# A change to a kernel

A Trainium2 kernel in raw Bass. Each change is traced through the code before it is run; then its result is given, and at the end why.

## The inputs

From the reference program:

~~~python
D_MODEL = 1024
BATCH = 1
SEQ = 256
DEPTH = 1
CHUNK = 128
N_SGU_GROUPS = 8
SGU_WIDTH = D_MODEL
SGU_GROUP_DIM = SGU_WIDTH // N_SGU_GROUPS
N_HEADS = 8
HEAD_DIM = 128
ATTN_WIDTH = N_HEADS * HEAD_DIM
Q_BLOCK = 128
D_FF = -(-8 * D_MODEL // (3 * 256)) * 256
EPS = 1e-6
_IN_SIZES = (SGU_WIDTH, SGU_WIDTH, ATTN_WIDTH, ATTN_WIDTH, ATTN_WIDTH, D_MODEL, D_MODEL, N_HEADS)
IN_WIDTH = sum(_IN_SIZES)
IN_SPLITS = tuple(int(s) for s in np.cumsum(_IN_SIZES)[:-1])
GRID_W = 64
N_MEM = 256
HEAD_DIM_2 = 64
MIX_WIDTH = D_MODEL
POOL_WIDTH = MIX_WIDTH // 4
POOL_WINDOWS = (2, 4, 8, 16)
POOL_GROUP = POOL_WIDTH // len(POOL_WINDOWS)
MLSTM_WIDTH = MIX_WIDTH // 4
MLSTM_HEADS = MLSTM_WIDTH // HEAD_DIM_2
MLSTM_CHUNK = 128
MLSTM_CONV = 5
ATTN_Q_WIDTH = MIX_WIDTH // 2
ATTN_Q_HEADS = ATTN_Q_WIDTH // HEAD_DIM_2
ATTN_KV_HEADS = ATTN_Q_HEADS // 4
ATTN_KV_WIDTH = ATTN_KV_HEADS * HEAD_DIM_2
ROPE_THETA = 10000.0
IN_COLS = sum(IN_SPLITS_2)
CA_HEADS = 4
N_EXPERTS = 16
def setup_inputs(seed=0):
    out = dict(first_inputs(seed))
    for name, value in second_inputs(seed + 1).items():
        if name != "x":
            out[name + "_2"] = value
    return out
def setup_inputs(seed=0):
    import zlib
    import numpy as np
    out = dict(_drawn_inputs(seed))
    spreads = {}
    factors = {'norm_mix_g_2': 2.904,
     'pool_scale_2': 4.181,
     'mlstm_norm_g_2': 6.765,
     'q_norm_g_2': 8.0,
     'k_norm_g_2': 8.0,
     'norm_mem_g_2': 8.0,
     'norm_ffn_g_2': 3.372}
    for name, (base, spread) in spreads.items():
        noise = np.random.default_rng([zlib.crc32(name.encode()), seed]).standard_normal(out[name].shape)
        drawn = base * np.exp(spread * noise) if base else spread * noise
        out[name] = jnp.asarray(drawn.astype(out[name].dtype))
    for name, factor in factors.items():
        out[name] = (out[name] * factor).astype(out[name].dtype)
    return out
~~~

## The kernel

This version passes the check below. Parts that the changes do not touch are left out, as marked.

~~~python
from contextlib import ExitStack
import concourse.bass as bass
from concourse import mybir
F32 = mybir.dt.float32
F32R = mybir.dt.float32r
U8 = mybir.dt.uint8
U32 = mybir.dt.uint32
ACT = mybir.ActivationFunctionType
ALU = mybir.AluOpType
AX = mybir.AxisListType
P = 128
T = 256
D = 1024
KD = 8
# ... lines 15 to 18 left out
EPS = 1e-6
NEG = -1e30
SC = P ** -0.5
U_VA, U_Q, U_K = (0, 2), (4, 8), (6, 10)
U_GB, U_VS, U_GA, U_U, U_OUT, U_CK = 12, 16, 20, 24, 28, 32
U_UP = tuple(34 + 6 * (f // 4) + f % 4 for f in range(16)) + tuple(range(58, 64))
U_DOWN = tuple(38 + 6 * (f // 4) + f % 4 // 2 for f in range(16)) + tuple(64 + i // 2 for i in range(6))
# ... lines 26 to 31 stand in the diff
              (2, 2), (4, 2), (11, 1), (20, 2), (6, 2), (0, 2))
class Signal:
    def __init__(self, sem):
        self.sem, self.count, self.value = sem, 0, {}
    def up(self, *names):
        self.count += 1
        for name in names:
            self.value[name] = self.count
        return self.sem, 1
    def at(self, *names):
        return self.sem, max(self.value.get(name, 0) for name in names)
    def so_far(self):
        return self.sem, self.count
class Count:
# ... lines 46 to 49 left out
    memset = affine_select = max = max_index = match_replace = dma_start = nop = op
# ... lines 51 to 58 left out
def build(nc, ctx, io, out):
# ... lines 60 to 66 left out
    def at(kb):
        return int((kb - 0.5) * 1024)
    def low(kb):
        return int(kb * 1024)
    X = place("X", [P, 2, D], F32, 0)
    CON = place("CON", [P, NCON], F32, low(8))
# ... lines 73 to 144 left out
    HS = place("HS", [P, 2, T], F32, at(190))
# ... lines 146 to 162 left out
    OTH = place("OTH", [P, 4, T], F32R, at(23))
    OTL = place("OTL", [P, 4, T], F32R, at(27))
# ... lines 165 to 170 left out
    AFF = place("AFF", [P, 2, 16], F32, low(10.5))
    COLS = place("COLS", [P, 2, 16], F32, low(10.625))
# ... lines 173 to 181 left out
    ORDER = place("ORDER", [P, 384], F32, at(17))
    CMP = place("CMP", [P, T], F32, at(18.5))
# ... lines 184 to 198 left out
    PB = [ctx.enter_context(nc.psum_tensor(f"PB{i}", [P, 512], F32)) for i in range(8)]
    ident = CON[:, 0:128]
# ... lines 201 to 209 left out
    cols = iter(range(256))
    def small(n=1):
        c = [next(cols) for _ in range(n)]
        return SM[:, c[0]:c[0] + n]
    prod, turn, mixd, moe = (Signal(sem(n)) for n in ("s_product", "s_turned", "s_mixed", "s_expert"))
    hi, act = Signal(sem("s_high")), Signal(sem("s_activated"))
    lo, vec = Signal(sem("s_low")), Signal(sem("s_formed"))
    lop, gps = Signal(sem("s_low_pool")), Signal(sem("s_pooled"))
# ... lines 218 to 232 left out
    halves = [slice(0, 512), slice(512, 1024)]
    tiles = [slice(0, P), slice(P, T)]
    wfv = WFR[:, 0:T].rearrange("p (k c) -> p k c", k=KD)
    gwv = [w[:, :].rearrange("p (k c) -> p k c", k=KD) for w in (GWH, GWL)]
    def row(name, n):
# ... lines 238 to 240 left out
    def half(i):
        return slice(64 * (i % 2), 64 * (i % 2) + 64)
    def raw_in(u):
        return s_w[u % NRAW], 16 * (u // NRAW + (u % NRAW > 1))
    def piece_at(p):
        u, c = p // 4, slice(512 * (p % 4), 512 * (p % 4) + 512)
        return RAW[u % NRAW][:, c], SPH[u % NSPLIT][:, c], SPL[u % NSPLIT][:, c]
    def with_gain(p):
        if p < 16:
            return [(slice(0, 512), GCOL[:, p % 8:p % 8 + 1])]
        if p < GAINED:
            return [(slice(256 * i, 256 * i + 256), GCOL[:, 2 * (p % 4) + i:2 * (p % 4) + i + 1]) for i in range(2)]
        if 4 * U_CQ <= p < 4 * U_CQ + 8:
            return [(slice(0, 512), GMEM[:, p - 4 * U_CQ:p - 4 * U_CQ + 1])]
        return []
    def unit_at(u, nk):
        return (SPH[u % NSPLIT][:, :].rearrange("p (k c) -> p k c", k=nk),
                SPL[u % NSPLIT][:, :].rearrange("p (k c) -> p k c", k=nk))
    ss = {n: [small(), small()] for n in ("x0", "x1", "po0", "po1", "pr0", "pr1", "fo0", "fo1", "mi0", "mi1", "me0", "me1", "ro0", "ro1")}
    rn = {n: small() for n in ss}
    first_act = small()
    fox_small = [[small(2) for _ in range(3)] for _ in range(8)]
    vsum = small(4)
    vn_small = [[small() for _ in range(3)] for _ in range(2)]
    rot_small = [[small(10), small(10)] for _ in range(2)]
    at_small = [[small(4), small(4)] for _ in range(4)]
    sv_small = [small(4) for _ in range(4)]
# ... lines 268 to 274 stand in the diff
        pair = io["wgu"][2 * e + g // 2] if g < 4 else io["wdn"][e]
        return pair[:, 4 * UNIT * (g % 2):4 * UNIT * (g % 2) + 4 * UNIT]
    def chunk_at(n):
        g, q = divmod(n, 4)
        return RING[SLOT_OF[g]][:, UNIT * q:UNIT * q + UNIT]
# ... lines 280 to 293 left out
    def tensor(e):
# ... lines 295 to 300 left out
        def mm3(out_, lh, ll, rh, rl, first, final):
            e.matmul(out_, ll, rh, start=first, stop=False)
            e.matmul(out_, lh, rl, start=False, stop=False)
            return e.matmul(out_, lh, rh, start=False, stop=final)
        def wblock(u, s, bank, ah, al, *names):
            hv, lv = unit_at(u, KD)
            for k in range(KD):
                need_piece(4 * u + k // 2)
                c = slice(s * P, (s + 1) * P)
                i = mm3(PB[bank][:, 0:T], hv[:, k, c], lv[:, k, c], ah[:, k, :], al[:, k, :], k == 0, k == KD - 1)
            i.then_inc(*prod.up(*names, *([("unit", u)] if s == 1 else [])))
        def wide(u, s, bank, *names, rows=XT, high=XTH):
            hv, lv = unit_at(u, KD)
# ... lines 314 to 319 left out
            i.then_inc(*prod.up(*names, *([("unit", u)] if s == 1 else [])))
        def rk(u, k, xk, bank, ah, al, tile, first, final):
            need_piece(4 * u + k)
            hv, lv = unit_at(u, 4)
            x = tiles[tile]
            return mm3(PB[bank][:, :], ah[:, xk, x], al[:, xk, x], hv[:, k, :], lv[:, k, :], first, final)
        def rtile(u, bank, tile, input_at, name, ah=XTH, al=XTL, between=None):
            for j in range(2):
# ... lines 328 to 330 left out
                if j == 0:
                    if tile == 1:
                        i.then_inc(*prod.up(("unit", u)))
                    if between:
                        between()
            i.then_inc(*prod.up(name, *([("unit", u + 1)] if tile == 1 else [])))
        def turn_tile(src, tile, banks, waits, frees, name):
            for j in range(2):
                e.wait_ge(*waits[j])
                if frees:
                    e.wait_ge(*frees[j])
                for k in range(4 * j, 4 * j + 4):
                    i = e.transpose(PB[banks[j]][:, (k % 4) * P:(k % 4 + 1) * P], src[:, tile, k * P:(k + 1) * P], ident)
                i.then_inc(*turn.up((name, tile, j)))
        e.wait_ge(*gps.at("warm"))
        for _ in range(13):
# ... lines 347 to 353 left out
        for half_ in range(2):
            for j in range(2):
                for k, t in [(k, t) for k in range(4) for t in range(2)]:
# ... lines 357 to 359 left out
                    if k == 3 and (j or t):
                        i.then_inc(*prod.up(*([("va", half_, t)] if j else []), *([("unit", U_VA[half_] + j)] if t else [])))
# ... lines 362 to 378 left out
        def fox_turn(h):
# ... lines 380 to 384 left out
            i.then_inc(*turn.up(("fox", h)))
# ... lines 386 to 481 left out
        def ffn_down(f, t, *names):
            u, kk, x = U_DOWN[f], f % 2, tiles[t]
            hv, lv = unit_at(u, 4)
# ... lines 485 to 609 left out
        def memory_values(q):
            c, t = divmod(q, 2)
            u = U_CV + c
            hv, lv = unit_at(u, KD)
# ... lines 614 to 637 left out
        def out2(t, n, ks):
            for k in ks:
# ... lines 640 to 645 left out
                if k == 7:
                    i.then_inc(*prod.up(("out2", t, n), *([("unit", u)] if t else [])))
                elif k == 3 and t:
                    i.then_inc(*prod.up(("unit", u)))
# ... lines 650 to 660 left out
        for b in range(2):
            for t in range(2):
                i = e.transpose(PB[b][:, tiles[t]], HS[:, t, b * P:(b + 1) * P], ident)
            i.then_inc(*turn.up(("hs", b)))
# ... lines 665 to 668 left out
        turn_tile(X, 0, (0, 1), [vec.at(("add", 0, j)) for j in range(2)], [vec.at(("ct", 6 + j)) for j in range(2)], "cross")
        out2(1, 1, range(2, 8))
        QB, TB, SB = (4, 6), (5, 7), ((0, 1), (2, 3))
        def ca_turn_query(t):
# ... lines 673 to 676 left out
            i.then_inc(*turn.up(("ca_q", t)))
# ... lines 678 to 684 left out
        def ca_turn(t):
            for j in range(2):
# ... lines 687 to 691 left out
                i.then_inc(*turn.up(("ca_p", t, j)))
# ... lines 693 to 698 left out
        def ca_query(t, ks):
            for k in ks:
# ... lines 701 to 703 left out
                if k == 7:
                    i.then_inc(*prod.up(("ca_q", t), *([("unit", U_CQ + 1)] if t else [])))
                elif k == 3 and t:
                    i.then_inc(*prod.up(("unit", U_CQ)))
        def ca_out(t, n, ks):
            u = U_CO + n
            for k in ks:
                if n == k == 0:
                    e.wait_ge(*vec.at(("ca_o", t)))
                i = rk(u, k, k, SB[t][n], OTH, OTL, t, k == 0, k == 3)
                if k == 3:
                    i.then_inc(*prod.up(("ca_out", t, n), *([("unit", u)] if t else [])))
        e.wait_ge(*act.at(("attn_pt", 3, 0)))
        ca_query(0, range(4))
        turn_tile(X, 1, (2, 3), [vec.at(("add", 1, j)) for j in range(2)], [vec.at(("add", 0, n)) for n in range(2)], "cross")
# ... lines 719 to 729 left out
        ca_out(0, 0, range(4))
        ca_out(0, 1, (0,))
        ca_turn(1)
        ca_out(0, 1, (1,))
        ca_values(1)
        ca_out(0, 1, (2, 3))
        def keep_busy(b, n):
            for _ in range(n):
                e.matmul(PB[b][:, 0:P], ident, ident, start=True, stop=True)
        def router_parts(t):
            for k in range(KD):
                if k == 0:
                    e.wait_ge(*(vec.at(("ht", t))))
                elif k == 4:
                    e.wait_ge(*(act.at(("ht", t))))
                c = k % 4
                i = e.matmul(PB[4 + t][32 * c:32 * c + 32, 0:P], RWG[:, k, :], HT[:, k, tiles[t]], start=k < 4, stop=k >= 4)
            i.then_inc(*mixd.up(("parts", t)))
# ... lines 748 to 763 stand in the diff
                e.wait_ge(*vec.at(("res", 1, 0)))
# ... lines 765 to 771 stand in the diff
            else:
                e.wait_ge(*gps.at(("places", q)))
            if q > 1:
                e.wait_ge(*vec.at(("sel", q - 2)))
            e.matmul(PB[5 + 2 * (q % 2)][:, 0:P], ONER[:, :], BD[:, q, :, :].rearrange("p e c -> p (e c)"),
# ... lines 777 to 782 left out
        def gather_first(k):
# ... lines 784 to 786 left out
            for t in range(2):
                i = e.matmul(PB[b][:, 0:32], X[:, t, k * P:(k + 1) * P], SEL0[:, t, :], start=t == 0, stop=t == 1)
            i.then_inc(*moe.up(("first", k)))
        def gather(x):
            e.wait_ge(*(vec.at(("y", x - 2, 2)) if x > 1 else vec.at("cols")))
            for k in range(KD):
                for t in range(2):
                    i = e.matmul(PB[3][:, 32 * k:32 * k + 32], X[:, t, k * P:(k + 1) * P], SEL[:, t, 32 * x:32 * x + 32], start=t == 0, stop=t == 1)
            i.then_inc(*moe.up(("gather", x)))
        def expert_in(x, k):
            if x == 0:
                e.wait_ge(*act.at(("xs", 0, k)))
            elif k == 0:
                e.wait_ge(*vec.at(("xs", x)))
# ... lines 801 to 807 stand in the diff
                i.then_inc(*moe.up(("chunk", x, n)))
                if x == 0 and n == 0:
                    gather_first(1)
        def expert_hidden(x):
            if x == 15:
                e.wait_ge(*act.at(("gf", 1)))
                keep_busy(3, 5)
            e.wait_ge(*vec.at(("sgm", x)))
            e.wait_ge(*(vec.at("sel0") if x == 0 else act.at(("gf", 0)) if x == 15 else vec.at(("y", x - 1, 3))))
            for j in range(4):
                i = e.transpose(PB[2][:, j * P:(j + 1) * P], SG[:, j * P:(j + 1) * P], ident)
            i.then_inc(*turn.up(("sg", x)))
# ... lines 820 to 839 left out
        def combine(x, m):
            g, c = GT[x % 2], slice(T * (m % 2), T * (m % 2) + T)
            late = x == 15 and m >= 2
            banks = [t if late and m == 3 else 4 + 2 * t + m // 2 for t in range(2)]
            for t, b in enumerate(banks):
                if x == 0 and m % 2 == 0:
                    e.wait_ge(*(vec.at(("index", 0)) if b == 4 else vec.at(("sel", 2)) if b == 5 else act.at(("xs", 0, 7)) if b == 6 else vec.at(("sel", 3))))
                    e.matmul(PB[b][:, :], ident, X[:, t, T * m:T * m + 512], start=True, stop=False)
# ... lines 848 to 868 left out
        i.then_inc(*moe.up("cols"))
        gather(1)
        for x in range(16):
            if x:
                expert_in(x, 0)
                combine(x - 1, 3)
                for k in range(1, KD):
# ... lines 876 to 878 left out
                    if x == 15:
                        if k == 5:
                            e.wait_ge(*gps.at("ones"))
                            e.wait_ge(s_gf, 16)
                            for i in range(2):
                                e.matmul(PB[2 + i][:, :], ONES[:, :], FROW[:, halves[i]], start=True, stop=True).then_inc(*moe.up(("gf", i)))
# ... lines 885 to 905 left out
    def scalar(e):
        done = [0]
        def high(n):
            for _ in range(n):
# ... lines 910 to 917 left out
                elif q == 0:
                    e.wait_ge(*raw_in(u))
                    if u >= NSPLIT:
                        e.wait_ge(*prod.at(("unit", u - NSPLIT)))
                if p == 4 * U_CQ:
                    e.wait_ge(s_gmem, 16)
                src, h, _ = piece_at(p)
# ... lines 925 to 929 left out
        def squares_in(t, h, name, at_):
            e.wait_ge(*at_)
            e.activation(XN[:, t, halves[h]], X[:, t, halves[h]], ACT.Square, scale=1.0 / 32, accum_out=ss[name][h]).then_inc(*act.up((name, h)))
# ... lines 933 to 1001 left out
        def joined(dst, bank, name, scale=1.0):
# ... lines 1003 to 1024 left out
        def fox_scores(h):
            i = h % 2
            nm, rs, _ = fox_small[h]
# ... lines 1028 to 1059 left out
        for h in range(2):
            high(8)
            for t in range(2):
                e.wait_ge(*prod.at(("vs", h, t)))
                e.activation(XN[:, t, halves[h]], PB[2 - 2 * h + t][:, :], ACT.Gelu_apprx_tanh,
                             accum_out=vsum[:, 2 * t + h:2 * t + h + 1]).then_inc(*act.up(("vs", t, h)))
        for t in range(2):
            nmu, ms, _ = vn_small[t]
# ... lines 1068 to 1218 left out
        def taps(b):
# ... lines 1220 to 1222 left out
            e.activation(CO[:, b, :], CI[:, b, 0:T], ACT.Copy, scale=CW[:, b, 0:1]).then_inc(*act.up(("tap", b, 0)))
            for j in range(1, 5):
                if b == 3:
                    e.wait_ge(*gps.at(("tap", 1, j)))
                e.activation(TAP[j - 1][:, :], CI[:, b, j:j + T], ACT.Copy, scale=CW[:, b, j:j + 1]).then_inc(*act.up(("tap", b, j)))
        def attn_scores(i):
            nm, rs = at_small[i]
            e.wait_ge(*vec.at(("attn_m", i)))
            if i > 1:
                e.wait_ge(*turn.at(("attn", i - 2, 1)))
            for j in range(2):
                for t in range(2):
                    n = 2 * j + t
                    e.activation(SP_[2 * (i % 2) + j][:, t * T:t * T + T], PB[2 + 2 * (i % 2) + j][:, t * T:t * T + T], ACT.Exp, scale=0.125,
                                 bias=nm[:, n:n + 1], accum_out=rs[:, n:n + 1]).then_inc(*act.up(("attn_e", i, n)))
# ... lines 1238 to 1242 left out
        def attn_turn(i):
            for j in range(2):
                e.wait_ge(*turn.at(("attn", i, j)))
# ... lines 1246 to 1253 left out
        for pr, bank in ((0, 1), (1, 0)):
# ... lines 1255 to 1260 left out
        for pr in range(2):
            e.activation(CTH[:, pr, :], PB[1][:, T * pr:T * pr + T], ACT.Copy, scale=PSC[:, pr:pr + 1]).then_inc(*act.up(("ct", pr)))
# ... lines 1263 to 1268 left out
        for b in (1, 3):
            e.wait_ge(*gps.at(("tap", b, 4)))
            e.activation(QK[:, b, :], CO[:, b, :], ACT.Tanh, scale=0.5).then_inc(*act.up(("qk", b)))
# ... lines 1272 to 1291 left out
        e.activation(HQ[:, :, :], HS[:, :, :], ACT.Square).then_inc(*act.up("hq"))
# ... lines 1293 to 1299 left out
        def cross_squares(t):
            for h in range(2):
# ... lines 1302 to 1304 left out
                e.activation(XJ[:, :], X[:, t, halves[h]], ACT.Square, scale=1.0 / 32, accum_out=ss[f"me{t}"][h]).then_inc(*act.up((f"me{t}", h)))
# ... lines 1306 to 1308 left out
        for j in range(2):
            high_turned(1, j, 2 + j, XQH, turn.at(("cross", 1, j)), "xq")
        high(2)
        QB, TB, SB = (4, 6), (5, 7), ((0, 1), (2, 3))
        def ca_query(t):
            e.wait_ge(*prod.at(("ca_q", t)))
            e.wait_ge(*gps.at(("r", f"me{t}")))
            e.activation(QR[:, :, tiles[t]], PB[QB[t]][:, :].rearrange("p (h c) -> p h c", h=4), ACT.Copy, scale=rn[f"me{t}"]).then_inc(*act.up(("ca_q", t)))
        def ca_turn_query(t):
            e.wait_ge(*turn.at(("ca_q", t)))
            e.activation(CQ[:, :, tiles[t]], PB[TB[t]][:, :].rearrange("p (h c) -> p h c", h=4), ACT.Copy).then_inc(*act.up(("ca_qt", t)))
        def ca_scores(t):
            nm, rs = ca_small[t]
            for j in range(2):
                e.wait_ge(*vec.at(("ca_m", t, j)))
                for h in (2 * j, 2 * j + 1):
                    e.activation(CP[:, 2 * h:2 * h + 2, tiles[t]], PB[SB[t][j]][:, (h % 2) * T:(h % 2) * T + T].rearrange("p (s c) -> p s c", s=2),
                                 ACT.Exp, scale=SC, bias=nm[:, h:h + 1], accum_out=rs[:, h:h + 1]).then_inc(*act.up(("ca_e", t, h)))
        def ca_turn(t):
            for j in range(2):
                e.wait_ge(*turn.at(("ca_p", t, j)))
                e.activation(CPT[:, t, 2 * j:2 * j + 2, :], PB[SB[t][j]][:, :].rearrange("p (h c) -> p h c", h=2), ACT.Copy).then_inc(*act.up(("ca_pt", t, j)))
        def ca_values(t):
            e.wait_ge(*mixd.at(("ca_v", t)))
            e.activation(OTH[:, :, tiles[t]], PB[QB[t]][:, :].rearrange("p (h c) -> p h c", h=4), ACT.Copy).then_inc(*act.up(("ca_o", t)))
# ... lines 1334 to 1337 left out
        ca_scores(0)
        ca_query(1)
        ca_turn(0)
        ca_turn_query(1)
        ca_values(0)
# ... lines 1343 to 1356 stand in the diff
            e.activation(LP[t][:, :], PB[4 + t][:, 0:P], ACT.Copy).then_inc(*act.up(("parts", t)))
# ... lines 1358 to 1370 stand in the diff
            e.activation(XS[0][:, k, :], PB[3 + 3 * (k % 2)][:, 0:32], ACT.Copy, scale=RG[:, k:k + 1]).then_inc(*act.up(("xs", 0, k)))
        def expert_hidden(x):
            e.wait_ge(*moe.at(("chunk", x, 15)))
            if x:
                e.wait_ge(*turn.at(("sg", x - 1)))
            e.activation(SG[:, :], PB[0][:, :], ACT.Silu).then_inc(*act.up(("sg", x)))
            e.wait_ge(*turn.at(("sg", x)))
# ... lines 1378 to 1380 left out
        def expert_out(x, m):
# ... lines 1382 to 1386 left out
            if (x, m) == (0, 0):
                e.wait_ge(*vec.at("cols"))
            e.activation(YH[m % 2][:, :], PB[3 - m % 2][:, 0:T], ACT.Copy, scale=COLS[:, 1, x:x + 1]).then_inc(*act.up(("y", x, m)))
# ... lines 1390 to 1394 left out
        for x in range(16):
# ... lines 1396 to 1398 left out
            if x == 15:
                e.wait_ge(*moe.at(("chunk", 15, 11)))
                for i in range(2):
                    e.wait_ge(*moe.at(("gf", i)))
                    e.activation(GF[:, halves[i]], PB[2 + i][:, :], ACT.Copy).then_inc(*act.up(("gf", i)))
# ... lines 1404 to 1406 left out
        def part_squares(t, m, at_, before):
            c = slice(0, 512) if m == 1 else slice(0, T)
            e.wait_ge(*at_)
            e.wait_ge(*before)
            e.activation(SG[:, c], PB[4 + 2 * t + m // 2][:, c], ACT.Square, scale=1.0 / 32, accum_out=MS3[:, t, m - 1:m]).then_inc(*act.up(("part", t, m)))
# ... lines 1412 to 1418 left out
        e.wait_ge(*act.at(("part", 1, 2)))
        e.activation(SG[:, 0:T], PB[0][:, T:2 * T], ACT.Square, scale=1.0 / 32, accum_out=MS3[:, 0, 2:3]).then_inc(*act.up(("part", 0, 3)))
        e.wait_ge(*gps.at("r_all"))
        e.activation(YG[:, 0, 0:512], YG[:, 0, 0:512], ACT.Copy, scale=r_all[:, 0:1]).then_inc(*act.up("out"))
        e.wait_ge(*act.at("out"))
        e.dma_start(out[0:P, 0:512], YG[:, 0, 0:512]).then_inc(s_out, 16)
    def vector(e):
# ... lines 1426 to 1440 left out
        def low_turned(t, j, bank, h, l, name):
            ps = PB[bank][:, :].rearrange("p (k c) -> p k c", k=4)
            e.wait_ge(*act.at((name, t, j)))
            e.tensor_tensor(l[:, 4 * j:4 * j + 4, tiles[t]], ps, h[:, 4 * j:4 * j + 4, tiles[t]].bitcast(F32), ALU.subtract).then_inc(*vec.up((name, t, j)))
        def mean_square(name, *at_):
            m = ss[name]
            for a in at_:
                e.wait_ge(*a)
            e.scalar_tensor_tensor(out=m[0], in0=m[0], scalar=EPS, in1=m[1], op0=ALU.add, op1=ALU.add).then_inc(*vec.up(("ms", name)))
        def prenorm(t, name, g, gain_value, out_name):
# ... lines 1451 to 1454 left out
            for h in range(2):
                c = halves[h]
                e.scalar_tensor_tensor(out=XN[:, t, c], in0=X[:, t, c], scalar=rn[name], in1=G[g][:, c], op0=ALU.mult, op1=ALU.mult).then_inc(*vec.up((out_name, t, h)))
        def postnorm(t, name, g, gain_value, out_name):
            if t == 0:
                e.wait_ge(s_g[g], gain_value)
            for h in range(2):
                e.wait_ge(*act.at((name, h)))
                e.tensor_tensor(XN[:, t, halves[h]], PB[4 + 2 * t + h][:, :], G[g][:, halves[h]], ALU.mult).then_inc(*vec.up())
            mean_square(name)
            e.wait_ge(*gps.at(("r", name)))
            for h in range(2):
                c = halves[h]
                e.scalar_tensor_tensor(out=X[:, t, c], in0=XN[:, t, c], scalar=rn[name], in1=X[:, t, c], op0=ALU.mult, op1=ALU.add).then_inc(*vec.up((out_name, t, h)))
        def low_block(k):
            e.wait_ge(*act.at(("xr", k)))
            e.tensor_tensor(XRL[:, k, :].rearrange("p (t c) -> p t c", t=2), XR[:, k // 2, :, k % 2, :],
                            XRH[:, k, :].rearrange("p (t c) -> p t c", t=2).bitcast(F32), ALU.subtract).then_inc(*vec.up(("xr", k)))
        def low_pair(pr):
            e.wait_ge(*act.at(("xr", 2 * pr)))
            e.tensor_tensor(XRL[:, 2 * pr:2 * pr + 2, :].rearrange("p k (t c) -> p k t c", t=2), XR[:, pr, :, :, :].rearrange("p t k c -> p k t c"),
                            XRH[:, 2 * pr:2 * pr + 2, :].rearrange("p k (t c) -> p k t c", t=2).bitcast(F32),
                            ALU.subtract).then_inc(*vec.up(("xr", 2 * pr), ("xr", 2 * pr + 1)))
# ... lines 1478 to 1503 left out
        def joined(dst, bank, name, scale=1.0):
# ... lines 1505 to 1523 left out
        def fox_scores(h):
            i, S = h % 2, PB[4 + h % 2]
            nm, rs, ri = fox_small[h]
# ... lines 1527 to 1573 left out
        for t in range(2):
            nmu, ms, r = vn_small[t]
# ... lines 1576 to 1635 left out
            e.tensor_tensor(g[:, :], g[:, :], PB[b0][:, 0:T], ALU.add).then_inc(*vec.up(("up", f, 0)))
            e.wait_ge(*act.at(("up", f, 1)))
            e.tensor_tensor(v[:, :], v[:, :], PB[b0 + 1][:, 0:T], ALU.add).then_inc(*vec.up(("up", f, 1)))
# ... lines 1639 to 1666 left out
        def rotary_squares(t):
            ms, _ = rot_small[t]
# ... lines 1669 to 1672 left out
        def rotary(t):
            _, r = rot_small[t]
# ... lines 1675 to 1733 left out
        def attn_scores(i):
            nm, _ = at_small[i]
# ... lines 1736 to 1740 left out
        def attn_norm(i):
            _, rs = at_small[i]
# ... lines 1743 to 1772 left out
        def scan_values(h):
# ... lines 1774 to 1781 left out
            e.wait_ge(*vec.so_far())
            e.tensor_tensor(rv, ov[:, :, :, 64], rv, ALU.max).then_inc(*vec.up())
            e.wait_ge(*vec.so_far())
            e.reciprocal(rd, rd).then_inc(*vec.up())
            e.wait_ge(*vec.so_far())
            e.tensor_tensor(HN[:, :, :], PB[1][:, 0:260].rearrange("p (c e) -> p c e", c=4)[:, :, 0:64],
                            rd.unsqueeze(2).to_broadcast([P, 4, 64]), ALU.mult).then_inc(*vec.up(("hn", h)))
            e.wait_ge(*vec.so_far())
# ... lines 1790 to 1795 left out
        for pr in range(2):
            e.scalar_tensor_tensor(out=CTL[:, pr, :], in0=PB[1][:, T * pr:T * pr + T], scalar=PSC[:, pr:pr + 1], in1=CTH[:, pr, :].bitcast(F32),
                                   op0=ALU.mult, op1=ALU.subtract).then_inc(*vec.up(("ct", pr)))
# ... lines 1799 to 1824 left out
        ms, r = hs_small
        hv = HS[:, :, :].rearrange("p t (h c) -> p (t h) c", c=64)
        e.wait_ge(*act.at("hq"))
        e.tensor_reduce(ms, HQ[:, :, :].rearrange("p t (h c) -> p (t h) c", c=64), AX.X, ALU.add).then_inc(*vec.up())
        e.wait_ge(*vec.so_far())
        e.tensor_scalar(ms, ms, 4.0 / 64, 4 * EPS, op0=ALU.mult, op1=ALU.add).then_inc(*vec.up("hs_ms"))
        low(4)
        e.wait_ge(*gps.at("hs"))
        e.tensor_tensor(hv, hv, r.unsqueeze(2).to_broadcast([P, 8, 64]), ALU.mult).then_inc(*vec.up())
        e.wait_ge(*vec.so_far())
# ... lines 1835 to 1839 left out
        def add_tile(t, bank, kind, name, ns=range(2)):
            for n in ns:
                e.wait_ge(*prod.at((kind, t, n)))
                e.tensor_tensor(X[:, t, halves[n]], X[:, t, halves[n]], PB[bank + n][:, :], ALU.add).then_inc(*vec.up((name, t, n)))
        add_tile(0, 2, "out2", "add")
# ... lines 1845 to 1847 left out
        add_tile(1, 6, "out2", "add")
        mean_square("me0", act.at(("me0", 1)))
# ... lines 1850 to 1853 left out
        mean_square("me1", act.at(("me1", 1)))
        QB, SB = (4, 6), ((0, 1), (2, 3))
        def ca_scores(t):
            nm, rs = ca_small[t]
            for j in range(2):
                c = nm[:, 2 * j:2 * j + 2]
                e.wait_ge(*mixd.at(("ca_s", t, j)))
                e.tensor_reduce(c, PB[SB[t][j]][:, :].rearrange("p (h s) -> p h s", h=2), AX.X, ALU.max).then_inc(*vec.up())
                e.wait_ge(*vec.so_far())
                e.tensor_scalar(c, c, -SC, None, op0=ALU.mult).then_inc(*vec.up(("ca_m", t, j)))
            for j in range(2):
                r = rs[:, 2 * j:2 * j + 2]
                e.wait_ge(*act.at(("ca_e", t, 2 * j + 1)))
                e.reciprocal(r, r).then_inc(*vec.up())
                e.wait_ge(*vec.so_far())
                for h in (2 * j, 2 * j + 1):
                    a = CP[:, 2 * h:2 * h + 2, tiles[t]]
                    e.tensor_scalar(a, a, rs[:, h:h + 1], None, op0=ALU.mult).then_inc(*vec.up(("ca_p", t, h)))
        def ca_values(t):
            e.wait_ge(*act.at(("ca_o", t)))
            e.tensor_tensor(OTL[:, :, tiles[t]], PB[QB[t]][:, :].rearrange("p (h c) -> p h c", h=4), OTH[:, :, tiles[t]].bitcast(F32), ALU.subtract).then_inc(*vec.up(("ca_o", t)))
        ca_scores(0)
        ca_values(0)
        ca_scores(1)
        add_tile(0, 0, "ca_out", "res", (0,))
        ca_values(1)
        add_tile(0, 0, "ca_out", "res", (1,))
# ... lines 1881 to 1921 stand in the diff
            w = e.tensor_scalar(SEL0[:, t, :], COUNT, rank[:, t:t + 1], rn[f"ro{t}"], op0=ALU.is_equal, op1=ALU.mult)
        w.then_inc(*vec.up("sel0"))
        tables = [PB[4][0:16, 0:T], AFT[0][:, :], AFT[1][:, :], AFT[0][:, :]]
        e.wait_ge(*turn.at(("aff", 1)))
        for q in range(4):
            s8 = slice(8 * q, 8 * q + 8)
# ... lines 1928 to 1930 left out
            e.wait_ge(*vec.so_far())
# ... lines 1932 to 1936 left out
        e.wait_ge(*vec.so_far())
        e.tensor_tensor(BD[:, 3, :, :], IDXF[:, s8].unsqueeze(1).to_broadcast([16, 16, 8]),
                        ident[0:16, 0:16].unsqueeze(2).to_broadcast([16, 16, 8]), ALU.mult).then_inc(*vec.up(("places", 3)))
        for q in range(4):
            place_of = PB[5 + 2 * (q % 2)][:, 0:P].rearrange("p (e c) -> p e c", e=16)
            e.wait_ge(*mixd.at(("places", q)))
            for t in range(2):
                dst = SEL[:, t, :].rearrange("p (e c) -> p e c", e=16)[:, :, 8 * q:8 * q + 8]
                w = e.tensor_scalar(dst, place_of, PIOTA[:, t:t + 1], rn[f"ro{t}"], op0=ALU.is_equal, op1=ALU.mult)
# ... lines 1946 to 1950 left out
        def expert_hidden(x):
            e.wait_ge(*act.at(("sg", x)))
            e.tensor_tensor(SG[:, :], SG[:, :], PB[1][:, :], ALU.mult).then_inc(*vec.up(("sgm", x)))
            if x == 0:
                e.wait_ge(s_iota, 32)
                e.wait_ge(*vec.at("cols"))
            if x > 1:
                e.wait_ge(*moe.at(("comb", x - 2, 3, 1)))
            e.tensor_scalar(GT[x % 2][:, :], IOTA[:, :], COLS[:, 0, x:x + 1], None, op0=ALU.is_equal).then_inc(*vec.up(("gt", x)))
        def expert_out(x, m):
            e.wait_ge(*act.at(("y", x, m)))
# ... lines 1962 to 1968 stand in the diff
                gather(x + 1)
            expert_hidden(x)
            for m in range(4):
                expert_out(x, m)
        e.wait_ge(*act.at(("gf", 1)))
# ... lines 1974 to 1979 left out
        def scaled(t, m):
            c = slice(0, 512) if m == 1 else slice(512, 768)
            if t == 0:
                e.wait_ge(*act.at(("part", t, m)))
# ... lines 1984 to 1994 left out
        e.wait_ge(*vec.so_far())
        e.tensor_tensor_reduce(XL[:, 1, 0:T], SQ[:, :], SQ[:, :], 1.0 / D, 0.0, ALU.mult, ALU.add, MS3[:, 1, 2:3]).then_inc(*vec.up())
        e.wait_ge(*act.at(("part", 0, 3)))
        e.wait_ge(*gps.at("eps"))
        e.wait_ge(*vec.so_far())
        e.tensor_reduce(total, MS3[:, :, :], AX.X, ALU.add).then_inc(*vec.up("total"))
# ... lines 2001 to 2003 left out
        e.wait_ge(*vec.so_far())
        for i, (t, h) in enumerate(((0, 1), (1, 1), (1, 0))):
            y = YG[:, t, halves[h]]
            e.tensor_scalar(y, y, r_all[:, t:t + 1], None, op0=ALU.mult).then_inc(*vec.up(("out", i)))
    def gpsimd(e):
# ... lines 2009 to 2013 left out
        def low(*pieces):
            for p in pieces:
                src, h, l = piece_at(p)
                e.wait_ge(hi.sem, p + 1)
                e.tensor_tensor(l, src, h.bitcast(F32), ALU.subtract).then_inc(*lop.up())
# ... lines 2019 to 2032 left out
        e.affine_select(out=WT[:, :, :], in_=WT[:, :, :], compare_op=ALU.is_ge, fill=0.0, base=0, pattern=[[0, 8], [1, P]],
# ... lines 2034 to 2052 left out
        def attn_norm(i):
            _, rs = at_small[i]
            e.wait_ge(*vec.at(("attn_r", i)))
            for n in range(4):
                a = SP_[2 * (i % 2) + n // 2][:, n % 2 * T:n % 2 * T + T]
                w = e.tensor_scalar(a, a, rs[:, n:n + 1], None, op0=ALU.mult)
# ... lines 2059 to 2063 left out
        power(hs_small[1], hs_small[0], vec.at("hs_ms"), "hs")
        norm_power("me0")
        norm_power("me1")
        e.wait_ge(*turn.at(("hs", 1)))
        e.memset(RWG[:, :, 16:32], 0.0)
        e.tensor_tensor(RWG[:, :, 0:16], RW[:, :, :], RG[:, :].unsqueeze(2).to_broadcast([P, KD, 16]), ALU.mult).then_inc(*gps.up("rwg"))
# ... lines 2070 to 2078 stand in the diff
            e.wait_ge(*vec.at(("index", q)))
            e.tensor_copy(IDXF[:, s8], IDXU[:, s8]).then_inc(*gps.up(("index", q)))
            e.wait_ge(*gps.at(("index", q)))
            e.tensor_tensor(BD[:, q, :, :], IDXF[:, s8].unsqueeze(1).to_broadcast([16, 16, 8]),
                            ident[0:16, 0:16].unsqueeze(2).to_broadcast([16, 16, 8]), ALU.mult).then_inc(*gps.up(("places", q)))
        e.wait_ge(*vec.at(("places", 3)))
# ... lines 2085 to 2089 left out
        e.memset(MS3[:, :, 3:4], EPS).then_inc(*gps.up("eps"))
        power(r_all, total, vec.at("total"), "r_all")
    def sync(e):
        for t in range(2):
            c = slice(512 * t, 512 * t + 512)
# ... lines 2095 to 2098 left out
        for i in range(2):
            c = slice(1024 * i, 1024 * i + 1024)
            e.dma_start(RAW[1][:, c], io["wst"][1][:, c]).then_inc(s_next[i], 16)
        e.dma_start(RAW[2][:, :], io["wst"][2]).then_inc(s_w[2], 16)
        for t in range(2):
            e.dma_start(X[:, t, :], io["x"][t * P:(t + 1) * P, :]).then_inc(s_x[t], 16)
# ... lines 2105 to 2112 left out
        def fill(first):
            n = dict(FIRST_FILL)[first]
            slot, q = divmod(first, 4)
            c = slice(UNIT * q, UNIT * (q + n))
            e.dma_start(RING[slot][:, c], weights_of(0, SLOT_OF.index(slot))[:, c]).then_inc(s_fill[first], 16)
        for u in range(3, NU):
            unit_split(u - NRAW)
            e.dma_start(RAW[u % NRAW][:, :], io["wst"][u]).then_inc(s_w[u % NRAW], 16)
            if u == NU - 5:
                e.wait_ge(*prod.at(("unit", U_CV + 1)))
# ... lines 2123 to 2125 left out
            elif u == NU - 4:
                e.wait_ge(*mixd.at(("scan_v", 3)))
                fill(14)
                e.wait_ge(*turn.at(("attn", 3, 1)))
# ... lines 2130 to 2133 left out
            elif u == NU - 2:
                e.wait_ge(*turn.at(("hs", 1)))
# ... lines 2136 to 2139 left out
        e.wait_ge(*prod.at(("unit", NU - 5)))
# ... lines 2141 to 2146 left out
        e.wait_ge(*prod.at(("unit", NU - 4)))
        fill(2)
        e.wait_ge(*prod.at(("unit", NU - 3)))
# ... lines 2150 to 2152 left out
        e.wait_ge(*prod.at(("unit", NU - 2)))
        fill(6)
        e.wait_ge(*prod.at(("unit", NU - 1)))
        fill(0)
        def part(x, g, q, n, s):
# ... lines 2158 to 2187 left out
        for i, (t, h) in enumerate(((0, 1), (1, 1), (1, 0))):
            e.wait_ge(*vec.at(("out", i)))
            e.dma_start(out[t * P:(t + 1) * P, halves[h]], YG[:, t, halves[h]]).then_inc(s_out, 16)
# ... lines 2191 to 2202 left out
def lay_out(inputs):
# ... lines 2204 to 2217 left out
        both = np.stack([c, s]).astype(f32).reshape(2, 2, P, 64)
# ... lines 2219 to 2241 left out
    def gu_chunk(j):
        cols = [m[:, P * f:P * f + P] for f in (2 * j, 2 * j + 1) for m in (wg, wu)]
        return w_chunk(np.concatenate(cols, axis=1))
# ... lines 2245 to 2253 left out
    order = [h for b in range(4) for h in (b, 4 + b)]
# ... lines 2255 to 2338 left out
~~~

## The check

Each version is built for the chip and then run in the instruction-level simulator with its race detector on. The run must end, and the outputs must be finite and agree with the reference within bounds. A version can fail by a data race, a semaphore race, a deadlock, NaN or inf, wrong values, a read of memory that it has not written, or a refusal by the build. The simulator fills memory that was never written with NaN and refuses most reads of bytes that still belong to an earlier tile.

## Change 1, to the kernel above

~~~diff
--- before.py
+++ after.py
@@ -26,6 +26,7 @@
 U_AQ, U_AB, U_CONV, U_POOL, U_CV, U_OUT2, U_CQ, U_CO, NU = 67, 69, 71, 73, 75, 77, 81, 83, 85
 POOL_PIECES = ()
 GAINED = 24
+GROWN = 2.0 ** 64
 HIGH_FFN = (4, 4, 4, 4, 12, 4, 4, 4, 12, 4, 4, 4, 12, 5, 5, 5, 13, 5, 5, 5, 5, 5)
 SLOT_OF = (4, 5, 2, 3, 0, 1)
 FIRST_FILL = ((16, 2), (13, 1), (14, 1), (18, 1), (15, 1), (19, 1), (22, 2), (12, 1), (10, 1), (8, 1), (9, 1),
@@ -268,7 +269,7 @@
     hs_small = [small(8), small(8)]
     ca_small = [[small(4), small(4)] for _ in range(2)]
     af_small = [[small(), small()] for _ in range(2)]
-    rank_parts, rank = small(4), small(2)
+    rank, ss_last = small(2), small()
     MS3 = small(8).rearrange("p (t i) -> p t i", t=2)
     total, r_all = small(2), small(2)
     def weights_of(e, g):
@@ -748,16 +749,28 @@
         def router_logits(t):
             e.wait_ge(*act.at(("parts", t)))
             e.matmul(PB[4 + t][:, 0:16], LP[t][:, :], PICK, start=True, stop=True).then_inc(*mixd.up(("logits", t)))
+        def ca_out_last(n):
+            u, c = U_CO + 1, slice(T * n, T * n + T)
+            hv, lv = unit_at(u, 4)
+            for k in range(4):
+                i = mm3(PB[3][:, c], OTH[:, k, P:T], OTL[:, k, P:T], hv[:, k, c], lv[:, k, c], k == 0, k == 3)
+            i.then_inc(*prod.up(("ca_out", 1, 1 + n), *([("unit", u)] if n else [])))
+        def turn_last(part, blocks):
+            e.wait_ge(*vec.at(("res", 1, part)))
+            for k in blocks:
+                i = e.transpose(PB[6 + k // 4][:, (k % 4) * P:(k % 4 + 1) * P], X[:, 1, k * P:(k + 1) * P], ident)
+            i.then_inc(*turn.up(("route", 1, part)))
         ca_out(1, 0, range(4))
+        ca_out_last(0)
         turn_tile(X, 0, (4, 5), [vec.at(("res", 0, j)) for j in range(2)], None, "route")
-        ca_out(1, 1, range(2))
+        ca_out_last(1)
+        turn_last(0, range(4))
+        turn_last(1, (4, 5))
+        turn_last(2, (6, 7))
         e.wait_ge(*gps.at("rwg"))
         router_parts(0)
-        ca_out(1, 1, (2, 3))
+        router_parts(1)
         router_logits(0)
-        turn_tile(X, 1, (6, 7), [vec.at(("res", 1, j)) for j in range(2)], None, "route")
-        e.wait_ge(*act.at(("ht", 0)))
-        router_parts(1)
         router_logits(1)
         for t in range(2):
             if t == 0:
@@ -765,7 +778,7 @@
             e.wait_ge(*vec.at(("aff", t)))
             e.matmul(PB[2][:, tiles[t]], AFF[:, t, 0:1].to_broadcast([P, P]), ident, start=True, stop=True).then_inc(*mixd.up(("row", t)))
             e.transpose(PB[4][0:16, tiles[t]], AFF[:, t, :], ident).then_inc(*turn.up(("aff", t)))
-            keep_busy(7, 9 if t else 4)
+            keep_busy(7, 6 if t else 2)
         def places(q):
             if q == 3:
                 e.wait_ge(*vec.at(("places", q)))
@@ -801,7 +814,7 @@
             for b in range(2):
                 n = 2 * k + b
                 if k == 0:
-                    e.wait_ge(*(act.at(("sq", 1, b)) if x == 0 else vec.at(("sgm", x - 1)) if b else act.at(("sg", x - 1))))
+                    e.wait_ge(*(act.at(("sq", 1, 2 * b)) if x == 0 else vec.at(("sgm", x - 1)) if b else act.at(("sg", x - 1))))
                 need_chunk(chunk_in(x, n))
                 for c in range(4):
                     i = e.matmul(PB[b][32 * c:32 * c + 32, :], XS[x % 2][:, k, :], chunk_at(n)[:, 512 * c:512 * c + 512], start=k == 0, stop=k == KD - 1)
@@ -1343,14 +1356,15 @@
         ca_scores(1)
         ca_turn(1)
         ca_values(1)
-        def squares(t):
-            for h in range(2):
-                e.wait_ge(*vec.at(("res", t, h)))
-                if t:
-                    e.wait_ge(*act.at(("sq", 0, h)))
-                e.activation(PB[h][:, :], X[:, t, halves[h]], ACT.Square, scale=1.0 / 32, accum_out=ss[f"ro{t}"][h]).then_inc(*act.up(("sq", t, h)))
+        def squares(t, h):
+            e.wait_ge(*vec.at(("res", t, h)))
+            if t:
+                e.wait_ge(*act.at(("sq", 0, min(h, 1))))
+            c = halves[h] if t == 0 or h == 0 else slice(256 * h + 256, 256 * h + 512)
+            bank = PB[0][:, :] if h == 0 else PB[1][:, 0:c.stop - c.start] if h == 1 else PB[1][:, T:512]
+            e.activation(bank, X[:, t, c], ACT.Square, scale=1.0 / 32, accum_out=ss_last if h == 2 else ss[f"ro{t}"][h]).then_inc(*act.up(("sq", t, h)))
         def router_turned(t):
-            e.wait_ge(*turn.at(("route", t, 1)))
+            e.wait_ge(*turn.at(("route", t, 1 + t)))
             e.activation(HT[:, 4:8, tiles[t]], PB[5 + 2 * t][:, :].rearrange("p (k c) -> p k c", k=4), ACT.Copy).then_inc(*act.up(("ht", t)))
         def router_parts(t):
             e.wait_ge(*mixd.at(("parts", t)))
@@ -1358,13 +1372,16 @@
         def affinities(t):
             e.wait_ge(*vec.at(("aff_m", t)))
             e.activation(AFF[:, t, :], PB[4 + t][:, 0:16], ACT.Exp, bias=af_small[t][0], scale=rn[f"ro{t}"], accum_out=af_small[t][1]).then_inc(*act.up(("aff", t)))
-        squares(0)
+        for h in range(2):
+            squares(0, h)
+        squares(1, 0)
         router_turned(0)
+        squares(1, 1)
+        squares(1, 2)
+        router_turned(1)
         router_parts(0)
-        squares(1)
-        router_turned(1)
+        router_parts(1)
         affinities(0)
-        router_parts(1)
         affinities(1)
         def gather_first(k):
             e.wait_ge(*moe.at(("first", k)))
@@ -1881,41 +1898,45 @@
         def router_turned(t):
             e.wait_ge(*turn.at(("route", t, 0)))
             e.tensor_copy(HT[:, 0:4, tiles[t]], PB[4 + 2 * t][:, :].rearrange("p (k c) -> p k c", k=4)).then_inc(*vec.up(("ht", t)))
-        def counted(t, n, how, among, part_):
-            e.scalar_tensor_tensor(out=CMP[:, 0:n], in0=PB[2][:, 0:n], scalar=AFF[:, t, 0:1], in1=among, op0=how, op1=ALU.mult,
-                                   accum_out=rank_parts[:, part_:part_ + 1]).then_inc(*vec.up())
-        def affinities(t):
-            nmx, rs = af_small[t]
+        def counted(t):
+            e.scalar_tensor_tensor(out=CMP[:, :], in0=PB[2][:, 0:T], scalar=AFF[:, t, 0:1], in1=ORDER[:, P - P * t:384 - P * t],
+                                   op0=ALU.subtract, op1=ALU.is_gt, accum_out=rank[:, t:t + 1]).then_inc(*vec.up())
+        def logit_max(t):
+            nmx, _ = af_small[t]
             e.wait_ge(*mixd.at(("logits", t)))
             e.tensor_reduce(nmx, PB[4 + t][:, 0:16], AX.X, ALU.max).then_inc(*vec.up())
             e.wait_ge(*gps.at(("r", f"ro{t}")))
             e.wait_ge(*vec.so_far())
             e.tensor_scalar(nmx, nmx, rn[f"ro{t}"], -1.0, op0=ALU.mult, op1=ALU.mult).then_inc(*vec.up(("aff_m", t)))
-            if t:
-                e.wait_ge(*mixd.at(("row", 0)))
-                e.wait_ge(*gps.at("order"))
-                counted(0, P, ALU.is_equal, ORDER[:, 256:384], 1)
+        def affinities(t):
+            _, rs = af_small[t]
             e.wait_ge(*act.at(("aff", t)))
             e.reciprocal(rs, rs).then_inc(*vec.up())
             e.wait_ge(*vec.so_far())
-            e.tensor_scalar(AFF[:, t, :], AFF[:, t, :], rs, None, op0=ALU.mult).then_inc(*vec.up(("aff", t)))
+            e.tensor_scalar(AFF[:, t, :], AFF[:, t, :], rs, GROWN, op0=ALU.mult, op1=ALU.mult).then_inc(*vec.up(("aff", t)))
+        mean_square("ro0", act.at(("sq", 0, 1)))
+        add_tile(1, 2, "ca_out", "res", (0,))
         router_turned(0)
-        mean_square("ro0", act.at(("sq", 0, 1)))
-        add_tile(1, 2, "ca_out", "res")
+        e.wait_ge(*prod.at(("ca_out", 1, 1)))
+        e.tensor_tensor(X[:, 1, 512:768], X[:, 1, 512:768], PB[3][:, 0:T], ALU.add).then_inc(*vec.up(("res", 1, 1)))
+        first_parts = ss["ro1"][0]
+        e.wait_ge(*act.at(("sq", 1, 1)))
+        e.scalar_tensor_tensor(out=first_parts, in0=first_parts, scalar=EPS, in1=ss["ro1"][1], op0=ALU.add, op1=ALU.add).then_inc(*vec.up("ro1_parts"))
+        e.wait_ge(*prod.at(("ca_out", 1, 2)))
+        e.tensor_tensor(X[:, 1, 768:1024], X[:, 1, 768:1024], PB[3][:, T:512], ALU.add).then_inc(*vec.up(("res", 1, 2)))
         router_turned(1)
-        mean_square("ro1", act.at(("sq", 1, 1)))
+        e.wait_ge(*act.at(("sq", 1, 2)))
+        e.wait_ge(*vec.at("ro1_parts"))
+        e.tensor_tensor(first_parts, first_parts, ss_last, ALU.add).then_inc(*vec.up(("ms", "ro1")))
+        logit_max(0)
+        logit_max(1)
         affinities(0)
         affinities(1)
         e.wait_ge(*mixd.at(("row", 1)))
+        e.wait_ge(*gps.at("order"))
+        counted(0)
         e.wait_ge(*vec.so_far())
-        counted(0, T, ALU.is_gt, ORDER[:, 0:256], 0)
-        e.wait_ge(*vec.so_far())
-        counted(1, T, ALU.is_gt, ORDER[:, 0:256], 2)
-        e.wait_ge(*vec.so_far())
-        counted(1, T, ALU.is_equal, ORDER[:, 128:384], 3)
-        parts = rank_parts.rearrange("p (t w) -> p t w", t=2)
-        e.wait_ge(*vec.so_far())
-        e.tensor_tensor(rank, parts[:, :, 0], parts[:, :, 1], ALU.add).then_inc(*vec.up())
+        counted(1)
         e.wait_ge(s_iota, 16)
         e.wait_ge(*vec.so_far())
         for t in range(2):
@@ -1962,7 +1983,8 @@
             e.scalar_tensor_tensor(out=YL[m % 2][:, :], in0=PB[3 - m % 2][:, 0:T], scalar=COLS[:, 1, x:x + 1], in1=YH[m % 2][:, :].bitcast(F32),
                                    op0=ALU.mult, op1=ALU.subtract).then_inc(*vec.up(("y", x, m)))
         e.wait_ge(*moe.at("cols"))
-        e.tensor_copy(COLS[:, :, :], PB[3][:, 0:32].rearrange("p (j e) -> p j e", j=2)).then_inc(*vec.up("cols"))
+        e.tensor_copy(COLS[:, 0, :], PB[3][:, 0:16])
+        e.tensor_scalar(COLS[:, 1, :], PB[3][:, 16:32], 1.0 / GROWN, None, op0=ALU.mult).then_inc(*vec.up("cols"))
         gather(1)
         for x in range(15):
             if x:
@@ -2070,9 +2092,10 @@
         norm_power("ro0")
         norm_power("ro1")
         e.wait_ge(*mixd.at(("parts", 1)))
-        e.memset(ORDER[:, :], 1.0).then_inc(*gps.up("ones_order"))
+        e.memset(ORDER[:, 0:256], -1.0 / GROWN)
+        e.memset(ORDER[:, 256:384], 0.0).then_inc(*gps.up("ones_order"))
         e.wait_ge(*gps.at("ones_order"))
-        e.affine_select(out=ORDER[:, 256:384], in_=ORDER[:, 256:384], compare_op=ALU.is_ge, fill=0.0, base=-1, pattern=[[-1, P]],
+        e.affine_select(out=ORDER[:, 128:256], in_=ORDER[:, 128:256], compare_op=ALU.is_ge, fill=0.0, base=-1, pattern=[[-1, P]],
                         channel_multiplier=1).then_inc(*gps.up("order"))
         for q in range(3):
             s8 = slice(8 * q, 8 * q + 8)
~~~

### Trace

1. The hunks, in order.
 - Constants: `GROWN = 2.0 ** 64` is new. In `small`, `rank_parts` goes and `ss_last` comes.
 - Tensor: `ca_out(1, 1, …)` becomes `ca_out_last(0)` and `ca_out_last(1)` on PB[3] columns 0:256 and 256:512. X tile 1 is turned by three `turn_last` calls into PB[6] and PB[7]. The `router_parts` and `router_logits` calls are reordered, and the `keep_busy` counts fall.
 - Tensor: the first expert waits on `("sq", 1, 2 * b)`.
 - Scalar: `squares(t, h)` splits tile 1 in three, on PB[0] and both halves of PB[1]; the call order changes.
 - Vector: `counted` becomes one instruction per tile, `affinities` is split in two, and tile 1's residual add is split at columns 512, 768 and 1024.
 - Vector: COLS is written in two instructions. GpSimd: ORDER is refilled.

2. Small columns. Before, 4 + 2; now 2 + 1. The total shrinks, so space is no issue.

3. `ca_out_last` weights and inputs. It has no `need_piece`. Could unit U_CO+1 = 84 be unsplit? `ca_out(0, 1, (0,))`, `(1,)` and `(2, 3)` ran earlier on the same queue, and each goes through `rk`, whose `need_piece(4 * u + k)` covers k = 0..3. OTH and OTL for tile 1 come under `vec.at(("ca_o", 1))`, taken in `ca_out(1, 0, …)` at n == k == 0. PB[3]'s old contents were read by the scalar `ca_turn(1)` before `ca_values(1)`, so before that value. Closed.

4. `ca_out_last` accumulation. n=0: 12 matmuls into columns 0:256, the first with `start`. n=1: 12 into columns 256:512. Does the second start damage the first half? The Trainium skill's PSUM page says `first_mm` clears bits over the bank and leaves data alone. The n=0 group is already complete, so its sums stand. Values are right.

5. PB[3] in time. Tensor order: `ca_out_last(0)`, which raises `("ca_out", 1, 1)`; `turn_tile(X, 0, (4, 5), …)`, which waits on `("res", 0, 0)` and `("res", 0, 1)`; then `ca_out_last(1)`, whose body has no wait; then `turn_last(0, …)`, waiting on `("res", 1, 0)`.
 Vector order: `add_tile(1, 2, "ca_out", "res", (0,))` on PB[2]; `router_turned(0)`, waiting on turn `("route", 0, 0)`; then `e.wait_ge(*prod.at(("ca_out", 1, 1)))` and `e.tensor_tensor(X[:, 1, 512:768], …, PB[3][:, 0:T], ALU.add)`.
 Does anything keep this read apart from the n=1 writes? The read's prod value is raised before the n=1 matmuls issue, so it need not follow them. Its other constraint, `("route", 0, 0)`, is raised halfway through `turn_tile`, still before n=1. In the other direction, the tensor queue's waits before n=1 are on `res` of tile 0, which vector raised long before the read. No edge either way.

6. Does that matter when the columns differ? The bank is one: PB[3] is [128, 512] fp32 = 2048 bytes, exactly one bank, all four quadrants on both sides. The PSUM page says a TensorE write and a VectorE access to the same bank × quadrant collide even at disjoint columns, that hardware does not arbitrate, and that a colliding read returns wrong data. In time: after `("route", 0, 0)` vector copies 512 columns of PB[4], then reads PB[3]; meanwhile the tensor engine does four more transposes and twelve matmuls. Overlap is likely. The old code waited for the whole bank: `add_tile(1, 2, "ca_out", "res")` took `("ca_out", 1, 1)` raised at k == 3, after the last write. The kernel elsewhere steers clear of this shape: `combine` moves late m == 3 to banks 0 and 1 while `part_squares` reads the half for m == 2. This is a real unordered bank conflict.

7. The second half: `prod.at(("ca_out", 1, 2))` follows the last n=1 matmul, and no later PB[3] write appears before `gather_first`/`gather`, downstream of `sel0`. Closed.

8. `turn_last`. PB[6] was read by `ca_values(1)` on vector, which precedes `res` of tile 1 in that queue. PB[7]'s reader, the scalar `ca_turn_query(1)`, precedes the score chain that leads to `ca_o` of tile 1. k = 0..3 go to PB[6], 4, 5 and 6, 7 to PB[7]; X columns 512:768 and 768:1024 match parts 1 and 2. Scalar's `router_turned(1)` waits on `("route", 1, 2)`, the last. Closed.

9. `squares`. (1,0) takes columns 0:512 on PB[0]; (1,1) takes 512:768 on PB[1] 0:256; (1,2) takes 768:1024 on PB[1] 256:512, all on scalar. Vector sums `first_parts` + EPS + part 1 after `("sq", 1, 1)`, then adds `ss_last` after `("sq", 1, 2)` and its own `ro1_parts`. Three parts, each written first. Closed.

10. Deadlock. Scalar's `squares(1, 0)` now precedes `router_turned(0)`; it needs `("res", 1, 0)`, which vector raises before waiting on any turn. Vector's wait for `("ca_out", 1, 2)` needs only tile 0's turn. `logit_max(0)` follows vector's `ht` of tile 1, and tensor's `router_parts(1)` needs just both `ht`. No cycle.

11. Ranks. `row - own > ORDER`: a tie gives 0 > -2^-64, counted where the order says so, and 0 > 0 elsewhere. Tile 0 reads ORDER 128:384 (triangle, then zeros); tile 1 reads 0:256 (all -2^-64, then triangle). Growth by 2^64 is exact and within fp32, keeping nonzero gaps far above 2^-64 at ordinary affinities. `1.0 / GROWN` restores COLS[:, 1]. Its first write carries no increment, but the next instruction on the same queue does; this closes only as far as the in-order queue goes.

12. Weighing. Arithmetic, waits and dependencies otherwise hold. The unordered pair on PB[3], tensor writing columns 256:512 and vector reading 0:256, is met first, before any output. The forecast is a PSUM bank conflict reported as a race.

Verdict before the run: it fails with a data race (chance of passing: 14 in 100).

### Result

The version failed with a data race.

~~~text
PsumBankConflict: PSUM bank conflict (core 0): DVE READ(PB3) and the earlier PE WRITE(PB3) both use PSUM bank 3, partitions 0-31, and nothing orders them: the earlier instruction is PE instruction #3030 and engine DVE is only synchronized with PE instructions through #3014.
Prior Instruction I-3740 :  PE Matmult out=[dt.float32@PB3_set+256:[[512, 128], [1, 256]]] in=[dt.float32r@SPH4_set+1792:[[2048, 128], [1, 256]], dt.float32r@OTH_set+896:[[1024, 128], [1, 128]]] start_tensor_calc=False stop_tensor_calc=True tile_size=(128, 128) tile_position=(0, 0)  update:S[s_product]++1
Current Instruction I-10039 : DVE TensorTensor wait:S[s_product]>=161 out=[dt.float32@X_set+1536:[[2048, 128], [1, 256]]] in=[dt.float32@X_set+1536:[[2048, 128], [1, 256]], dt.float32@PB3_set:[[512, 128], [1, 256]]] op=AluOpType.add  update:S[s_formed]++1
~~~

## Trying a fix

Steps 5 and 6 found it: PE #3030 writes PB3 columns 256:512, while DVE's add reads 0:256 after `s_product` 161 and knows PE only through #3014. Separate banks cure it and keep the overlap: PB[2] is free once `("res", 1, 0)` is raised.

~~~diff
--- before.py
+++ after.py
@@ -752,7 +752,9 @@
         def ca_out_last(n):
             u, c = U_CO + 1, slice(T * n, T * n + T)
+            if n:
+                e.wait_ge(*vec.at(("res", 1, 0)))
             hv, lv = unit_at(u, 4)
             for k in range(4):
-                i = mm3(PB[3][:, c], OTH[:, k, P:T], OTL[:, k, P:T], hv[:, k, c], lv[:, k, c], k == 0, k == 3)
+                i = mm3(PB[3 - n][:, 0:T], OTH[:, k, P:T], OTL[:, k, P:T], hv[:, k, c], lv[:, k, c], k == 0, k == 3)
             i.then_inc(*prod.up(("ca_out", 1, 1 + n), *([("unit", u)] if n else [])))
         def turn_last(part, blocks):
@@ -1924,5 +1926,5 @@
         e.scalar_tensor_tensor(out=first_parts, in0=first_parts, scalar=EPS, in1=ss["ro1"][1], op0=ALU.add, op1=ALU.add).then_inc(*vec.up("ro1_parts"))
         e.wait_ge(*prod.at(("ca_out", 1, 2)))
-        e.tensor_tensor(X[:, 1, 768:1024], X[:, 1, 768:1024], PB[3][:, T:512], ALU.add).then_inc(*vec.up(("res", 1, 2)))
+        e.tensor_tensor(X[:, 1, 768:1024], X[:, 1, 768:1024], PB[2][:, 0:T], ALU.add).then_inc(*vec.up(("res", 1, 2)))
         router_turned(1)
         e.wait_ge(*act.at(("sq", 1, 2)))
~~~

The second group writes PB[2] only after vector's add for columns 0:512 has read it, so PB[3] has no writer beside its reader. Vector raises `("res", 1, 0)` before waiting on a tile 0 turn, so the new wait closes no cycle. The next printed PB[2] write, `row`, waits on `("aff", t)`, which follows the new read in vector's queue. A second fault in the reordered router or the grown affinities could still show. Chance of passing: 82 in 100.

The patched version passed the check.

The run confirms that the second bank removes the conflict and that the new wait closes no cycle; no chip ran the patched version. The patch cures the fault: the second group's matmuls now write PB[2], so the add from PB[3] can still run beside them without sharing a bank. It adds one ordering: that group now also waits for tile 1's add on columns 0:512, the last reader of PB[2]. The router order and the grown affinities passed with it, though no run tested those hunks alone.

## Why change 1 failed

The Trainium skill's PSUM page decides it: TensorE and VectorE may not be in one bank and quadrant at once, even at disjoint columns. Before the change the add waited for a value raised at `k == 3`, after the bank's last write. A chip would be harmed if the accesses overlap: the page says that a colliding read mostly returns wrong data and that an error is raised. Not run on a chip.

The trace in hindsight. The forecast was right. Step 5 decided it, by showing that no wait joins the two sides, and step 6 applied the bank rule. Its "four more transposes and twelve matmuls" is 4 + 12 = 16, the message's 3030 − 3014.

Step 7 leans on the unprinted opening of `gather_first`. Step 11 closes the COLS write without its own increment only by queue order. The patched version keeps that write, the ORDER fill and the GROWN scaling, and passes, so the simulator accepts them. Its pass likewise fits step 10's finding of no cycle.

To carry over. When one matmul output is split into two column halves that are consumed separately, check whether both halves share a PSUM bank: a reader released after the first half must be ordered against the matmuls of the second, whatever columns each touches.
